# A change to a kernel

A Trainium2 kernel in Tile. Each change is traced through the code before it is run; then its result is given, and at the end why.

## The inputs

From the reference program:

~~~python
D_MODEL = 1024
BATCH = 1
SEQ = 512
DEPTH = 1
N_META = 16
GRID_W = 64
Q_BLOCK = 128
HEAD_DIM = 64
ROPE_THETA = 10000.0
EPS = 1e-6
A_HEADS = 8
A_KV_HEADS = 2
A_GROUP = A_HEADS // A_KV_HEADS
A_WIDTH = A_HEADS * HEAD_DIM
A_KV_WIDTH = A_KV_HEADS * HEAD_DIM
B_HEADS = 4
B_VDIM = 2 * HEAD_DIM
B_WIDTH = B_HEADS * B_VDIM
MIX_WIDTH = A_WIDTH + B_WIDTH
IN_WIDTH = A_WIDTH + 2 * A_KV_WIDTH + 3 * B_WIDTH
D_FF = -(-8 * D_MODEL // (3 * 256)) * 256
MLA_HEADS = 8
MLA_Q_RANK = 384
MLA_KV_RANK = 256
MLA_NOPE_DIM = 64
MLA_ROPE_DIM = 32
MLA_V_DIM = 64
MLA_QK_DIM = MLA_NOPE_DIM + MLA_ROPE_DIM
FOX_HEADS = 8
FOX_HEAD_DIM = 64
FOX_WIDTH = FOX_HEADS * FOX_HEAD_DIM
MIX_WIDTH_2 = MLA_HEADS * MLA_V_DIM + FOX_WIDTH
BLOCK_Q = 128
IN_SPLITS = (MLA_Q_RANK, MLA_KV_RANK, MLA_ROPE_DIM, FOX_WIDTH, FOX_WIDTH, FOX_WIDTH, FOX_HEADS)
IN_WIDTH_2 = sum(IN_SPLITS)
PEER_HEADS = 8
N_KEYS = 128
N_EXPERTS = N_KEYS * N_KEYS
PEER_QDIM = 256
PEER_HALF = PEER_QDIM // 2
def setup_inputs(seed=0):
    out = dict(first_inputs(seed))
    for name, value in second_inputs(seed + 1).items():
        if name != "x":
            out[name + "_2"] = value
    return out
def setup_inputs(seed=0):
    import zlib
    import numpy as np
    out = dict(_drawn_inputs(seed))
    spreads = {}
    factors = {'a_q_norm_g': 8.0,
     'a_k_norm_g': 8.0,
     'b_lambda_k1': 8.0,
     'b_lambda_q2': 8.0,
     'b_ada_2': 7.54,
     'norm1_g_2': 8.0,
     'mla_qa_g_2': 8.0,
     'mla_kva_g_2': 8.0,
     'w_uq_2': 2.899,
     'mla_q_g_2': 8.0,
     'mla_k_g_2': 8.0,
     'fox_q_g_2': 8.0,
     'fox_k_g_2': 8.0,
     'norm2_g_2': 8.0}
    for name, (base, spread) in spreads.items():
        noise = np.random.default_rng([zlib.crc32(name.encode()), seed]).standard_normal(out[name].shape)
        drawn = base * np.exp(spread * noise) if base else spread * noise
        out[name] = __import__('jax').numpy.asarray(drawn.astype(out[name].dtype))
    for name, factor in factors.items():
        out[name] = (out[name] * factor).astype(out[name].dtype)
    return out
~~~

## The kernel

This version passes the check below. Parts that the changes do not touch are left out, as marked.

~~~python
import math
from contextlib import ExitStack, contextmanager
import numpy as np
import concourse.bass as bass
import concourse.tile as tile
from concourse import mybir
F32 = mybir.dt.float32
F32R = mybir.dt.float32r
BF16 = mybir.dt.bfloat16
I32 = mybir.dt.int32
U32 = mybir.dt.uint32
AF = mybir.ActivationFunctionType
OP = mybir.AluOpType
AX = mybir.AxisListType
PSUM = bass.MemoryType.PSUM
DRAM = bass.MemoryType.DRAM
P = 128
NTOK = 512
NMETA = 16
# ... lines 20 to 25 stand in the diff
EARLY = 24
NS = 128
TD = NTOK - NS
NROW = 6
# ... lines 30 to 41 left out
_VECS = ["ga", "gf", "g1", "g2", "bada", "gqa", "gkva", "gsub", "foxq", "foxk", "mlaq", "mlak", "bf"]
_VW = {"ga": 8, "gf": 8, "g1": 8, "g2": 8, "bada": 48, "gqa": 3, "gkva": 2, "gsub": 1, "foxq": 1, "foxk": 1,
# ... lines 44 to 54 left out
def _arrays(i):
# ... lines 56 to 62 left out
    def heads(w, lo, n):
# ... lines 64 to 66 left out
    parts = [np.concatenate([ka, va], 1), qa]
# ... lines 68 to 84 left out
    parts = []
# ... lines 86 to 117 left out
    th = np.float32(10000.0)
# ... lines 119 to 133 left out
class Stream:
# ... lines 135 to 138 left out
        self.tiles, self.parts = {}, {}
        self.nraw, self.extra = 2, None
        self.left = {}
    def add(self, ap, widths, act=None, slow=0):
        first = len(self.pieces)
# ... lines 144 to 171 left out
    def pump(self, n=99):
        nc = self.nc
        self.load()
        while n > 0 and self.split < len(self.pieces):
            j = self.split
            e, off, w, act, slow = self.pieces[j]
            if sum(p[3] is None for p in self.pieces[self.freed:j]) >= self.depth or e >= self.loaded:
                break
            src = self.tiles[e][:, off:off + w]
            if act is not None:
                act(src)
                self.parts[j] = None
            else:
                hi = self.ring.tile([P, 1024], F32R, tag="wh", name="wh")
                lo = self.ring.tile([P, 1024], F32R, tag="wl", name="wl")
                nc.scalar.copy(out=hi[:, :w], in_=src)
                (nc.gpsimd if slow else nc.vector).tensor_tensor(out=lo[:, :w], in0=src, in1=hi[:, :w].bitcast(F32),
                                                                 op=OP.subtract)
                self.parts[j] = (hi, lo)
            self.left[e] -= 1
            self.split += 1
            n -= 1
            self.load()
    def get(self, j):
        while self.split <= j:
            before = self.split
            self.pump(1)
            assert self.split > before, (j, self.split, self.freed)
        return self.parts[j]
    def free(self, j):
        self.freed = max(self.freed, j)
        while self.freed < len(self.pieces) and self.pieces[self.freed][3] is not None and self.freed < self.split:
            self.freed += 1
def _merge(main, filler):
    free = 0.0
# ... lines 207 to 213 left out
    for _ in filler:
# ... lines 215 to 221 left out
def _run(gen):
    while True:
        try:
            next(gen)
        except StopIteration as e:
            return e.value
class Program:
# ... lines 229 to 246 left out
    def part(self, name):
        with self.tc.tile_pool(name="ph" + name, bufs=1) as self.ph:
            yield
    @contextmanager
    def banks(self, name, single, double=0):
        with ExitStack() as ctx:
            ent = lambda **k: ctx.enter_context(self.tc.tile_pool(space=PSUM, **k))
            self.psb = ent(name="psb" + name, bufs=single)
            if double:
                self.pss = ent(name="pss" + name, bufs=double)
            yield
    def slot(self, shape, dt=F32, name="m"):
        return self.mp.tile(shape, dt, tag="m", name=name)
    def pt(self, shape, dt=F32, name="pt"):
        return self.ptp.tile(shape, dt, tag="pt", name=name)
    def tmp(self, shape, dt=F32, name="p"):
        return self.pp.tile(shape, dt, tag="p", name=name)
# ... lines 264 to 267 left out
    def bank(self, shape=(P, 512), name="b"):
        return self.psb.tile(list(shape), F32, tag="b", name=name)
    def bank2(self, name="s2"):
        return self.pss.tile([P, 2, 512], F32, tag="s2", name=name)
# ... lines 272 to 286 left out
    def require(self, U, t):
        spare = self.spare
        while U.get("ready", 0) <= t:
            assert self.fill(), "the filler waits for what waits for it"
        self.spare = max(self.spare, min(spare, 0.0))
    def mm3(self, out, a, b, start, stop):
        mm = self.nc.tensor.matmul
        mm(out=out, lhsT=a[0], rhs=b[0], start=start, stop=False)
        mm(out=out, lhsT=a[0], rhs=b[1], start=False, stop=False)
        mm(out=out, lhsT=a[1], rhs=b[0], start=False, stop=stop)
# ... lines 297 to 299 left out
    def constants(self):
        nc, cp, d = self.nc, self.cp, self.d
        self.ident = cp.tile([P, P], F32, name="ident")
        self.identb = cp.tile([P, P], BF16, name="identb")
        self.maskb = cp.tile([P, P], BF16, name="maskb")
        self.ones = cp.tile([P, P], F32, name="ones")
        self.mhalf = cp.tile([P, 8], F32, name="mhalf")
        nc.vector.memset(self.ones, 1.0)
# ... lines 308 to 316 left out
        self.vt = cp.tile([P, nv], F32, name="vecs")
        nc.scalar.dma_start(out=self.vt, in_=d["vecs"])
        self.v, o = {}, 0
        for n in _VECS:
            self.v[n] = self.vt[:, o:o + _VW[n]]
            o += _VW[n]
        self.mod = cp.tile([P, 48], F32, name="mod")
# ... lines 324 to 336 stand in the diff
        self.rsqrt(r, v, n)
        return r
    def diag(self, r, n):
        dg = self.tmp([P, n * P], name="dg")
        self.nc.vector.tensor_tensor(out=dg.rearrange("p (i q) -> p i q", i=n),
                                     in0=self.ident.unsqueeze(1).to_broadcast([P, n, P]),
                                     in1=r[:, 0:n].unsqueeze(2).to_broadcast([P, n, P]), op=OP.mult)
        return dg
    def spread(self, r, n, ps):
        self.nc.tensor.matmul(out=ps[:, :n * P], lhsT=self.ones, rhs=self.diag(r, n), start=True, stop=True)
    def program(self):
        nc, d = self.nc, self.d
        self.st = st = Stream(nc, self.rawp, self.ringp, 5)
        ch = lambda name: [d[name][i] for i in range(d[name].shape[0])]
        two = [1024, 1024]
        self.pc = pc = {}
        pc["in"] = [st.add(a, two, slow=SLOW[0] if i > 2 else 0) for i, a in enumerate(ch("w_in"))][0]
        xts = [self.slot([P, 4, NKEY], name=f"xt{i}") for i in range(2)]
        self.constants()
        first = st.reserve(0)
        for i in range(2):
            s = slice(1024 * i, 1024 * i + 1024)
            nc.sync.dma_start(out=first[:, s], in_=d["w_in"][0][:, s])
            for j in range(0, 4, 2):
                nc.sync.dma_start(out=xts[i][:, j:j + 2],
                                  in_=d["xt"][i].rearrange("p (k t) -> p k t", k=4)[:, j:j + 2])
        pc["out"] = [st.add(a, two, slow=SLOW[1]) for a in ch("w_out")][0]
        gu, dn, ada = ch("w_gu"), ch("w_dn"), ch("w_ada")
        pc["gu"], pc["dn"] = {}, {}
        self.n_ada = 0
        na = 0
        for h in range(2):
            for f in range(FH):
                pc["gu"][h * FH + f] = st.add(gu[h * FH + f], two)
# ... lines 371 to 373 left out
            parts = [dn[5][:, 1024:2048]] * h + dn[6 * h:5 + 6 * h] + [dn[5][:, 0:1024]] * (1 - h)
            pc["dn"][h] = []
            for a in parts:
                j = st.add(a, two[:a.shape[1] // 1024])
                pc["dn"][h] += range(j, j + a.shape[1] // 1024)
# ... lines 379 to 382 left out
        pc["in2a"] = [st.add(a, two) for a in ch("w_in2a")][0]
        pc["in2f"] = [st.add(a, two, slow=SLOW[2]) for a in ch("w_in2f")][0]
        pc["mla"] = [st.add(a, [576, 512], slow=SLOW[3]) for a in ch("w_mla")]
        pc["o"] = [st.add(a, two, slow=SLOW[4]) for a in ch("w_o")][0]
        pc["pq"] = [st.add(a, two, slow=2) for a in ch("w_pq")][0]
        pu, pv = ch("pu"), ch("pv")
        pc["u"], pc["w"] = {}, {}
        for g in range(EARLY):
            pc["u"][g] = st.add(pu[g], two, slow=1)
# ... lines 392 to 396 left out
            early, late = early[2:], late[n:]
        for i, g in enumerate(self.order):
            n = self.order[i + 1] if i < 63 else 0
# ... lines 400 to 419 stand in the diff
    def x(self, k):
        return self.xr[k // 4][:, k % 4, :]
    def block1(self, xts):
        nc, st, d = self.nc, self.st, self.d
        ga = self.v["ga"]
        self.ah = [self.slot([P, 4, NKEY], F32R, name="ah") for _ in range(2)]
        self.al = [self.slot([P, 4, NKEY], F32R, name="al") for _ in range(2)]
# ... lines 427 to 430 left out
        xrow = [self.pt([P, 1024], name="xrow") for _ in range(5)]
# ... lines 432 to 434 left out
        for i in range(2):
            st.pump(1)
            for k in range(4 * i, 4 * i + 4):
                x = xts[i][:, k % 4, :]
                h, l = self.ah[i][:, k % 4, :], self.al[i][:, k % 4, :]
                nc.scalar.activation(out=h, in_=x, func=AF.Copy, scale=ga[:, k:k + 1])
                nc.vector.scalar_tensor_tensor(out=l, in0=x, scalar=ga[:, k:k + 1], in1=h.bitcast(F32),
                                               op0=OP.mult, op1=OP.subtract)
        self.tab = self.rotary_tables(*loads, self.slot)
        self.rs1 = self.ph.tile([P, 5], F32, name="rs1")
        self.rs1q = self.ph.tile([P, 5], F32, name="rs1q")
        nc.vector.memset(self.rs1, 1.0)
        s1, v = self.small(5), self.small(5)
        for i in range(5):
# ... lines 449 to 452 left out
            else:
                nc.scalar.activation(out=xrow[i][:n], in_=xrow[i][:n], func=AF.Square, accum_out=s1[:n, i:i + 1])
        for n, c in ((P, slice(0, 4)), (NMETA, slice(4, 5))):
# ... lines 456 to 460 left out
        A, B = {"nh": 8, "dv": 64}, [{"nh": 4, "dv": 128} for _ in range(2)]
        self.late = []
        self.mixed = {}
# ... lines 464 to 467 left out
        def filler():
# ... lines 469 to 472 left out
            st.pump()
            self.xr = [self.slot([P, 4, NTOK], name=f"xr{i}") for i in range(2)]
# ... lines 475 to 477 left out
            yield from self.since(32 + LAST1)
            yield from self.out_part(self.pc["out"], range(0, 4))
        self.filler = filler()
# ... lines 481 to 492 stand in the diff
            for j in range(2):
                self.mixed[k + 2 * i + j] = t[:, 0, j], t[:, 1, j]
    def lam(self, lv):
# ... lines 496 to 504 left out
        self.nlam = self.ph.tile([P, 1], F32, name="nlam")
        nc.vector.scalar_tensor_tensor(out=self.nlam, in0=e[:, 1:2], scalar=-lam0, in1=e[:, 0:1],
                                       op0=OP.add, op1=OP.subtract)
        self.gsub = self.ph.tile([P, 1], F32, name="gsubs")
# ... lines 509 to 517 left out
    def rotary_tables(self, tr, gn, new):
        nc = self.nc
        tab = new([P, 2, 2, 4, 64], name="tab")
        meta = self.ph.tile([NMETA, 1, 2, 1, 64], F32, tag="tabm", bufs=2, name="tabm")
        for n, t, tiles, qks in ((P, tab, slice(0, 4), range(2)), (NMETA, meta, slice(4, 5), range(1, 2))):
            m = tiles.stop - tiles.start
            for j, qk in enumerate(qks):
                for h in range(2):
                    g = gn[:n, qk, 32 * h:32 * h + 32].unsqueeze(1).to_broadcast([n, m, 32])
                    g2 = gn[:n, qk, 32 - 32 * h:64 - 32 * h].unsqueeze(1).to_broadcast([n, m, 32])
# ... lines 528 to 553 left out
    def products(self, ps, tok, n, first, width, per, last=False):
        st = self.st
        for k in range(8):
            hi, lo = st.get(first + k // per)
# ... lines 558 to 564 left out
    def head_sq(self, src, n, nh, w):
        nc = self.nc
        sq = self.tmp([P, nh, w], name="hsq")
# ... lines 568 to 579 left out
    def transposed(self, blocks, n, dst, tok, scale=None, rows=P):
        nc = self.nc
        nb = len(blocks)
        ps = self.bank((P, nb, P), name="tps")
# ... lines 584 to 586 left out
    def evac(self, hi, lo, ps, scale=None):
# ... lines 588 to 595 left out
    def proj1(self, U, unit, then={}):
        nc, st = self.nc, self.st
        first = self.pc["in"] + (0, 6, 12)[unit]
# ... lines 599 to 602 left out
        width = kw + dv
        per = 1024 // width
# ... lines 605 to 620 left out
        def keys(i, ps):
            n = P if i < 4 else NMETA
            ks = ps[:n, 0:kw].rearrange("p (h f) -> p h f", h=nk)
# ... lines 624 to 672 left out
    def tend(self, us):
        for e in self.late:
            e[0] += us
            if e[1][0][0] <= e[0]:
                e[1].pop(0)[1]()
        self.late = [e for e in self.late if e[1]]
        return us
# ... lines 680 to 693 left out
        ps = self.bank((P, 4, P), name="tp")
# ... lines 695 to 699 left out
        nc.scalar.copy(out=pt, in_=ps)
    def turn_back(self, os, k, t, scale=None):
        ps = self.bank((P, P), name="ot")
        self.nc.tensor.transpose(out=ps, in_=os, identity=self.ident)
        hi, lo = self.mixed[k]
        self.evac(hi[:, t * P:t * P + P], lo[:, t * P:t * P + P], ps, scale)
    def attend1(self, A, B):
# ... lines 707 to 710 left out
        at = [{} for _ in todo]
# ... lines 712 to 750 left out
        def values(i):
# ... lines 752 to 762 left out
            if u is None and k == 0:
                return
            e["os"] = os = self.ph.tile([P, P], F32, tag="os", bufs=4, name="os")
            if u is None:
# ... lines 767 to 770 left out
            else:
                nc.scalar.activation(out=os, in_=o, func=AF.Copy, scale=e["r"][:, 0:1])
                sq, e["ss"] = self.tmp([P, P], name="osq"), self.small(1)
                nc.scalar.activation(out=sq, in_=os, func=AF.Square, accum_out=e["ss"])
        def norm(i):
            if todo[i][3] is None:
                return
            e = at[i]
            v, r = self.small(1), self.small(1)
            nc.vector.tensor_scalar(out=v, in0=e["ss"], scalar1=1.0 / 128, scalar2=EPS, op0=OP.mult, op1=OP.add)
            self.rsqrt(r, v, 1)
            e["r"] = r
        def normed(i):
            if todo[i][3] is None:
                return
            e = at[i]
            nc.vector.tensor_scalar(out=e["os"], in0=e["os"], scalar1=e["r"], scalar2=None, op0=OP.mult)
        def back(i):
            U, t, h, u = todo[i]
            if u is None:
                if h % 2:
                    if h // 2 not in self.mixed:
                        self.mix_tiles(0, 2)
                    self.turn_back(at[i].pop("os"), h // 2, t)
            else:
                k = 4 + 2 * u + h
                if k not in self.mixed:
                    self.mix_tiles(4 + 2 * u)
# ... lines 799 to 822 stand in the diff
            nc.vector.scalar_tensor_tensor(out=x, in0=ps, scalar=gate[:, k:k + 1], in1=x, op0=OP.mult, op1=OP.add)
    def split_x(self, k, g):
        nc = self.nc
        h, l = self.ah[k // 4][:, k % 4, :], self.al[k // 4][:, k % 4, :]
# ... lines 827 to 859 stand in the diff
        if j == 0:
            self.cb = self.pt([P, 1024], name="cb")
            nc.scalar.activation(out=self.cb, in_=self.cr, func=AF.Silu)
            self.junk = self.pt([P, 1024], name="junk")
        self.n_ada += 1
        junk = self.junk
        nc.vector.scalar_tensor_tensor(out=junk, in0=src, scalar=1.0, in1=self.cb, op0=OP.mult, op1=OP.mult,
                                       accum_out=self.mod[:, j:j + 1])
        if j == 47:
# ... lines 869 to 874 stand in the diff
        nc.gpsimd.dma_start(out=self.cr, in_=bass.AP(tensor=a.tensor, offset=a.offset, ap=[[0, P], [1, 1024]]))
        for half in range(2):
            th = [self.slot([P, 4, NTOK], F32R, name="th") for _ in range(2)]
            tl = [self.slot([P, 4, NTOK], F32R, name="tl") for _ in range(2)]
            eh = [self.pt([P, 2, NTOK], F32R, name="eh") for _ in range(2)]
            el = [self.pt([P, 2, NTOK], F32R, name="el") for _ in range(2)]
            def part(a, e, f):
                return a[f // 4][:, f % 4] if f < 8 else e[(f - 8) // 2][:, (f - 8) % 2]
            def products(ps, j, k):
                hi, lo = st.get(j)
                s = slice(k * P, k * P + P)
                self.mm3(ps, (hi[:, s], lo[:, s]), (self.ah[k // 4][:, k % 4, :], self.al[k // 4][:, k % 4, :]),
                         k == 0, k == 7)
            def gated(f, pss):
                a = self.tmp([P, NTOK], name="gr")
                nc.vector.tensor_tensor(out=a, in0=pss[0], in1=rb, op=OP.mult)
# ... lines 891 to 893 left out
                nc.vector.tensor_tensor(out=t, in0=pss[1], in1=s_, op=OP.mult)
                h, l = part(th, eh, f), part(tl, el, f)
                nc.scalar.copy(out=h, in_=t)
                nc.vector.tensor_tensor(out=l, in0=t, in1=h.bitcast(F32), op=OP.subtract)
                st.pump(2)
            for f in range(FH):
                j = pc["gu"][half * FH + f]
                if half == 0 and f == 0:
                    four = [(self.bank(name="gu"), pc["gu"][i // 2] + i % 2) for i in range(4)]
                    for k in range(8):
                        for ps, i in four:
# ... lines 905 to 923 stand in the diff
                    pss = []
                    for which in range(2):
                        ps = self.bank(name="gu")
                        for k in range(8):
                            products(ps, j + which, k)
                        st.free(j + which + 1)
                        pss.append(ps)
                        st.pump(2)
                else:
                    continue
# ... lines 934 to 961 stand in the diff
        self.late = []
        self.compressed()
        U = [{} for _ in range(6)]
        self.mixed = {}
        self.at_step, self.spare = 0, 0.0
        t = [self.pt([P, 2, NTOK], F32R, name="mix") for _ in range(2)]
        for k in range(2):
            self.mixed[4 + k] = t[0][:, k], t[1][:, k]
        gate = mod[:, 16:24]
        def filler():
# ... lines 972 to 976 left out
            self.xr = [self.slot([P, 4, NTOK], name=f"xr{i}") for i in range(2)]
            for i in range(2):
                nc.scalar.dma_start(out=self.xr[i], in_=xd[i])
            st.pump()
            yield from self.out_part(self.pc["o"], range(4, 8), gate)
            yield from self.since(48 + LAST2)
            yield from self.out_part(self.pc["o"] + 4, range(0, 2), gate)
        self.filler = filler()
# ... lines 985 to 991 stand in the diff
        nc.gpsimd.dma_start(out=pi_, in_=d["pos"])
        pf = self.small(4)
        nc.vector.tensor_copy(out=pf, in_=pi_)
# ... lines 995 to 1005 left out
        c1, c2 = 6.25, 0.033203125
        c3 = 2 * math.pi - c1 - c2
        for w in range(2):
# ... lines 1009 to 1012 left out
            nc.vector.scalar_tensor_tensor(out=rr, in0=kk, scalar=-c2, in1=rr, op0=OP.mult, op1=OP.add)
# ... lines 1014 to 1019 left out
        for qk in range(2):
            for h in range(2):
                g = gn[:, qk, 16 * h:16 * h + 16].unsqueeze(1).to_broadcast([P, 4, 16])
                g2 = gn[:, qk, 16 - 16 * h:32 - 16 * h].unsqueeze(1).to_broadcast([P, 4, 16])
                nc.vector.tensor_tensor(out=self.tab2[:, qk, 0, :, 16 * h:16 * h + 16], in0=sc[:, 1], in1=g, op=OP.mult)
                o = self.tab2[:, qk, 1, :, 16 * h:16 * h + 16]
                if h:
                    nc.vector.tensor_tensor(out=o, in0=sc[:, 0], in1=g2, op=OP.mult)
                else:
                    nc.vector.scalar_tensor_tensor(out=o, in0=sc[:, 0], scalar=-1.0, in1=g2, op0=OP.mult, op1=OP.mult)
        self.gfox = self.ph.tile([P, 1], F32, name="gfox")
        nc.vector.tensor_tensor(out=self.gfox, in0=self.v["foxq"], in1=self.v["foxk"], op=OP.mult)
        self.gmla = self.ph.tile([P, 1], F32, name="gmla")
        nc.vector.memset(self.gmla, 1.0)
        nc.vector.tensor_tensor(out=self.gmla[0:64], in0=self.v["mlaq"][0:64], in1=self.v["mlak"][0:64], op=OP.mult)
    def compressed(self):
        nc, st = self.nc, self.st
        first = self.pc["in2a"]
        ch, cl = self.slot([P, 3, NTOK], F32R, name="cqh"), self.slot([P, 3, NTOK], F32R, name="cql")
        kv = self.slot([P, 2, 2, NTOK], F32R, name="ckv")
# ... lines 1040 to 1042 left out
        def done(b, ps):
            if b < 5:
                acc, j = (aq, b) if b < 3 else (ak, b - 3)
                dst = self.cq if b < 3 else self.ckv
                g = (self.v["gqa"] if b < 3 else self.v["gkva"])[:, j:j + 1]
                if j == 0:
                    nc.scalar.activation(out=acc, in_=ps, func=AF.Square)
                else:
                    sq = self.tmp([P, NTOK], name="csq")
                    nc.scalar.activation(out=sq, in_=ps, func=AF.Square)
                    nc.gpsimd.tensor_tensor(out=acc, in0=acc, in1=sq, op=OP.add)
# ... lines 1054 to 1071 stand in the diff
        nc = self.nc
        self.rq = self.rstd_cols([aq], 4, 384, "rq")
        self.rkv = self.rstd_cols([ak], 4, 256, "rkv")
        self.rq2 = self.ph.tile([P, 4], F32, name="rq2")
        nc.vector.scalar_tensor_tensor(out=self.rq2, in0=self.rq, scalar=1.0 / 96, in1=self.rq, op0=OP.mult, op1=OP.mult)
        self.rkv2 = self.ph.tile([P, 4], F32, name="rkv2")
        nc.vector.scalar_tensor_tensor(out=self.rkv2, in0=self.rkv, scalar=1.0 / 96, in1=self.rkv,
                                       op0=OP.mult, op1=OP.mult)
    def shared_key(self, kf):
        nc = self.nc
        ps = self.bank((P, 4, 40), name="kpt")
        for i in range(4):
            nc.tensor.transpose(out=ps[:, i, :], in_=kf[:, i * P:i * P + P], identity=self.ident[0:40, 0:40])
        self.kpr = self.ph.tile([P, 4, 32], F32, name="kpr")
        self.kss = self.ph.tile([P, 4], F32, name="kss")
        kcf = self.tmp([P, 4, 40], name="kc")
        nc.scalar.copy(out=kcf, in_=ps)
        kc = kcf[:, :, 0:32]
        sq = self.tmp([P, 4, 32], name="ksq")
        nc.vector.tensor_tensor(out=sq, in0=kc, in1=kc, op=OP.mult)
        nc.vector.reduce_sum(out=self.kss, in_=sq, axis=AX.X)
# ... lines 1093 to 1100 left out
    def forget(self, z):
# ... lines 1102 to 1104 left out
        nc.scalar.activation(out=e, in_=e, func=AF.Exp, scale=-1.0)
# ... lines 1106 to 1120 left out
    def forget_sums(self):
        nc, l, tri = self.nc, self.logs, self.tri
        ps = self.bank(name="fc")[0:8]
# ... lines 1124 to 1126 left out
        parts = self.slot([8, 6, NTOK], BF16, name="fparts")
# ... lines 1128 to 1142 left out
    def proj_fox(self, U, unit):
        nc, st = self.nc, self.st
        first = self.pc["in2f"] + 6 * unit
# ... lines 1146 to 1150 left out
        for i in range(8):
# ... lines 1152 to 1157 left out
            sq = self.head_sq(ps[:, 0:256].rearrange("p (h f) -> p h f", h=4), P, 4, 64)
# ... lines 1159 to 1173 left out
    def proj_mla(self, U, unit):
        nc, st = self.nc, self.st
        first = self.pc["mla"][unit]
# ... lines 1177 to 1183 left out
        for i in range(4):
# ... lines 1185 to 1198 left out
            sq = self.tmp([P, 320], name="hsq")
            nc.scalar.activation(out=sq, in_=pj[:, 0:320], func=AF.Square)
            qk = self.tmp([P, 2, 2, 96], name="qk")
            qs, ks = qk[:, 0], qk[:, 1]
# ... lines 1203 to 1232 left out
    def attend2(self, units):
# ... lines 1234 to 1236 left out
        at = [{} for _ in todo]
# ... lines 1238 to 1258 left out
        def exps(i):
            u, t, h = todo[i]
            e, k = at[i], h % 2
            s, nb = e.pop("s")
            n = (t + 1) * P
            e["sum"] = at[i - 1]["sum"] if k else self.small(2)
            e["p"] = self.tmp([P, n], name="prob")
            nc.scalar.activation(out=e["p"], in_=s, func=AF.Exp, bias=nb, accum_out=e["sum"][:, k:k + 1])
        def turn(i):
            u, t, h = todo[i]
            e, k = at[i], h % 2
            e["pt"] = at[i - 1]["pt"] if k else self.pt([P, 2, 4, P], name="pt")
            p = e.pop("p")
            ps = self.bank((P, 4, P), name="tp")
            for j in range(t + 1):
                nc.tensor.transpose(out=ps[:, j, :], in_=p[:, j * P:j * P + P], identity=self.ident)
            nc.scalar.copy(out=e["pt"][:, k, 0:t + 1, :], in_=ps[:, 0:t + 1, :])
        def values(i):
            u, t, h = todo[i]
            e, k = at[i], h % 2
            e["o"] = at[i - 1]["o"] if k else self.bank((P, 2, 64), name="ov")
# ... lines 1280 to 1282 left out
            if k:
                r = self.small(2)
                nc.vector.reciprocal(out=r, in_=e["sum"])
                e["os"] = self.ph.tile([P, P], F32, tag="os", bufs=3, name="os")
                nc.vector.tensor_tensor(out=e["os"].rearrange("p (a b) -> p a b", a=2), in0=e["o"],
                                        in1=r.unsqueeze(2).to_broadcast([P, 2, 64]), op=OP.mult)
        def back(i):
            u, t, h = todo[i]
            if h % 2:
                k = 4 + 2 * u + h // 2 if u < 2 else u - 2
                if k not in self.mixed:
                    self.mix_tiles(k - k % 2)
                self.turn_back(at[i]["os"], k, t)
# ... lines 1296 to 1302 stand in the diff
        for i in range(2):
            nc.scalar.dma_start(out=xe[i], in_=self.xr[i])
        self.iota = self.ph.tile([P, P], F32, name="iota")
        nc.gpsimd.iota(self.iota, pattern=[[1, P]], base=0, channel_multiplier=0, allow_small_or_imprecise_dtypes=True)
        self.iota16 = self.ph.tile([P, 8, 16], BF16, name="iota16")
# ... lines 1308 to 1311 left out
        keys = self.slot([P, 16, P], name="keys")
        nc.gpsimd.dma_start(out=keys, in_=d["keys"].rearrange("p (a n) -> p a n", a=16))
        self.hn = self.pt([P, 1024], name="hn")
        val = self.pt([P, 4, 16, 16], name="val")
        idx = self.pt([P, 4, 16, 16], U32, name="idx")
# ... lines 1317 to 1330 stand in the diff
            qp = self.tmp([P, NTOK], name="qp")
            nc.scalar.copy(out=qp, in_=pss[j])
            if j:
                self.halves(j - 1, prev, keys, val, idx)
# ... lines 1335 to 1339 left out
            prev = qp
            st.pump(2)
        last = (15, prev)
        early = self.early_u()
        self.rows = self.sparse()
# ... lines 1345 to 1353 stand in the diff
        for f in todo:
            f()
        nxt = None
        for i in range(64):
            self.ahead(i + 1)
            if i == 62:
                self.xr = [self.slot([P, 4, NTOK], name=f"xr{i}") for i in range(2)]
# ... lines 1361 to 1363 left out
            if i < 63:
                g = self.order[i + 1]
                if g >= EARLY:
                    nxt = self.weights(i + 1, _run(self.u_phase(g, self.tick)))
                    nxt[1][0]()
                elif nxt is None:
# ... lines 1370 to 1373 left out
            at = dict(zip((3, 5), todo[1:]))
            if i == 63:
                for _ in self.rows:
                    pass
                yt = [self.bank((P, 4, P), name="yt") for _ in range(2)]
# ... lines 1379 to 1381 left out
                for k in range(8):
                    self.finish(k, slice(0, NS), yt[k // 4][:, k % 4, 0:NS])
            if i < 62 and self.order[i + 2] < EARLY:
# ... lines 1385 to 1388 left out
                at[7] = at_end
            self.v_phase(i, w, at)
# ... lines 1391 to 1402 left out
        ps = self.bank((P, 4, P), name="hn")
        for k in range(4):
            nc.tensor.transpose(out=ps[:, k, :], in_=t[:, k, :], identity=self.ident)
        nc.scalar.copy(out=self.hn[:, i * 512:i * 512 + 512].rearrange("p (a b) -> p a b", a=4), in_=ps)
    def halves(self, j, qp, keys, val, idx):
        nc = self.nc
        ps = self.bank((P, 4, P), name="sc")
# ... lines 1410 to 1412 left out
        nc.scalar.copy(out=sc, in_=ps)
# ... lines 1414 to 1433 left out
    def fixed(self, ps, j, n=TD):
        hi, lo = self.st.get(j)
        for k in range(8):
            s = slice(k * P, k * P + P)
            self.mm3(ps[:, 0:n], (hi[:, s], lo[:, s]),
                     (self.ah[k // 4][:, k % 4, NTOK - n:], self.al[k // 4][:, k % 4, NTOK - n:]), k == 0, k == 7)
            yield 0.48
    def u_phase(self, g, tick=None):
        nc, st = self.nc, self.st
# ... lines 1443 to 1498 left out
    def dense_gates(self, t, ee, gt, first):
        nc = self.nc
        ps = self.bank((P, 3, P), name="et")
# ... lines 1502 to 1505 left out
        nc.scalar.copy(out=et[:, 0:3], in_=ps)
# ... lines 1507 to 1509 left out
        def ones(n):
# ... lines 1511 to 1546 left out
        add = nc.vector.tensor_tensor
        add(out=cand[:, :, 0:16], in0=s2, in1=s1[:, :, 0:1].to_broadcast([P, 8, 16]), op=OP.add)
# ... lines 1549 to 1551 left out
        add(out=cand[:, :, 72:80], in0=s1[:, :, 8:16], in1=s2[:, :, 0:1].to_broadcast([P, 8, 8]), op=OP.add)
# ... lines 1553 to 1667 left out
        nc, st = self.nc, self.st
# ... lines 1669 to 1711 left out
~~~

## The check

Each version is built for the chip and then run in the instruction-level simulator with its race detector on. The run must end, and the outputs must be finite and agree with the reference within bounds. A version can fail by a data race, a semaphore race, a deadlock, NaN or inf, wrong values, a read of memory that it has not written, or a refusal by the build. The simulator fills memory that was never written with NaN and refuses most reads of bytes that still belong to an earlier tile. Tile gives a tile its slot at its first write; tiles of one tag take their slots in the order in which the code first writes them, while other ready work may be reordered; a deadlock over slots is found when the kernel is built.

## Change 1, to the kernel above

~~~diff
--- before.py
+++ after.py
@@ -20,6 +20,8 @@
 NKEY = NTOK + NMETA
 HK = NKEY // 2
 EPS = 1e-6
+ALL = slice(0, NTOK)
+HALVES = (slice(0, 256), slice(256, 512))
 NF = 22
 FH = NF // 2
 NE2 = 128
@@ -324,13 +326,13 @@
     def row(self, lo, n):
         a = self.d["rows"][0:1, lo:lo + n]
         return bass.AP(tensor=a.tensor, offset=a.offset, ap=[[0, P], [1, n]])
-    def rstd_cols(self, acc, n, width, name, ps=None):
-        nc = self.nc
-        ps = self.bank((P, 4, 96), name="ssb") if ps is None else ps[:, 0, 0:384].rearrange("p (a b) -> p a b", a=4)
+    def rstd_cols(self, acc, n, width, name, first=0):
+        nc = self.nc
+        ps = self.bank((P, 4, 96), name="ssb")
         for i in range(n):
             for j, a in enumerate(acc):
-                nc.tensor.matmul(out=ps[:, i, :], lhsT=a[:, i * P:(i + 1) * P], rhs=self.ones[:, 0:96],
-                                 start=j == 0, stop=j == len(acc) - 1)
+                nc.tensor.matmul(out=ps[:, i, :], lhsT=a[:, (first + i) * P:(first + i + 1) * P],
+                                 rhs=self.ones[:, 0:96], start=j == 0, stop=j == len(acc) - 1)
         v = self.small(n)
         nc.vector.tensor_scalar(out=v, in0=ps[:, :n, 0], scalar1=1.0 / width, scalar2=EPS, op0=OP.mult, op1=OP.add)
         r = self.cp.tile([P, n], F32, name=name)
@@ -400,20 +402,18 @@
             if n >= EARLY:
                 pc["u"][n] = st.add(pu[n], two, slow=3)
             pc["w"][g] = st.add(pv[g], two, slow=3)
-        with ExitStack() as sb:
-            with self.banks("1", 4, 2):
-                with self.part("1"):
-                    self.block1(xts)
-                sb.enter_context(self.part("2"))
+        with self.part("1"), self.banks("1", 4, 2):
+            self.block1(xts)
+        with self.banks("2", 8):
+            with self.part("2"):
                 self.ffn()
-            if self.stop == "b1":
-                return self.dump()
-            with self.banks("2", 8):
+                if self.stop == "b1":
+                    return self.dump()
                 self.block2()
-        if self.stop == "b2":
-            return self.dump()
-        with self.part("3"), self.banks("3", 4, 2):
-            self.peer()
+                if self.stop == "b2":
+                    return self.dump()
+            with self.part("3"):
+                self.peer()
     def dump(self):
         for k in range(8):
             self.nc.sync.dma_start(out=self.out[k * P:(k + 1) * P, :], in_=self.x(k))
@@ -481,12 +481,6 @@
         self.weave(self.attend1(A, B), lambda i: SL1[0] if i < 32 else SL1[1] if i < 40 else SL1[2] if i < 48 else SL1[3])
         for _ in self.filler:
             pass
-        self.ah = [self.slot([P, 4, NTOK], F32R, name="ah") for _ in range(2)]
-        self.al = [self.slot([P, 4, NTOK], F32R, name="al") for _ in range(2)]
-        def done(k):
-            self.split_x(k, self.v["gf"])
-            self.square(k)
-        _run(self.out_part(self.pc["out"] + 4, range(4, 8), done=done))
     def mix_tiles(self, k, n=1):
         for i in range(n):
             t = self.slot([P, 2, 2, NTOK], F32R, name="mix")
@@ -799,24 +793,29 @@
                 self.turn_back(at[i].pop("os"), k, t, self.gsub)
         yield from _pipeline(len(todo), [(lambda i: turn(i, False, -1), 2), (scores, 0), (lambda i: turn(i, True, -2), 2),
                                          (exps, 0), (combine, 1), (values, 4), (norm, 5), (normed, 6), (back, LAST1)])
-    def out_part(self, first, ks, gate=None, done=None):
+    def out_part(self, first, ks, gate=None, done=None, parts=(ALL,), at={}):
         st = self.st
         per = 1024 // (len(ks) * P)
-        for dblk in range(8):
-            hi, lo = st.get(first + dblk // per)
-            ps = self.bank(name="po")
-            for n, k in enumerate(ks):
-                o = (dblk % per * len(ks) + n) * P
-                self.mm3(ps, (hi[:, o:o + P], lo[:, o:o + P]), self.mixed[k], n == 0, n == len(ks) - 1)
-                yield self.tend(0.65)
-            self.add_x(dblk, ps, gate)
-            if done:
-                done(dblk)
-            if dblk % per == per - 1:
-                st.free(first + dblk // per + 1)
-                st.pump(2)
-    def add_x(self, k, ps, gate):
-        nc, x = self.nc, self.x(k)
+        for i, c in enumerate(parts):
+            n_ = c.stop - c.start
+            for dblk in range(8):
+                hi, lo = st.get(first + dblk // per)
+                ps = self.bank(name="po")[:, 0:n_]
+                for n, k in enumerate(ks):
+                    o = (dblk % per * len(ks) + n) * P
+                    self.mm3(ps, (hi[:, o:o + P], lo[:, o:o + P]), [m[:, c] for m in self.mixed[k]],
+                             n == 0, n == len(ks) - 1)
+                    yield self.tend(3 * n_ / 2400)
+                self.add_x(dblk, ps, gate, c)
+                if done:
+                    done(dblk, c)
+                if dblk % per == per - 1 and i == len(parts) - 1:
+                    st.free(first + dblk // per + 1)
+                    st.pump(2)
+                if (i, dblk) in at:
+                    at[i, dblk]()
+    def add_x(self, k, ps, gate, c):
+        nc, x = self.nc, self.x(k)[:, c]
         if gate is None:
             nc.vector.tensor_tensor(out=x, in0=ps, in1=x, op=OP.add)
         else:
@@ -827,33 +826,57 @@
         nc.scalar.activation(out=h, in_=self.x(k), func=AF.Copy, scale=g[:, k:k + 1])
         nc.vector.scalar_tensor_tensor(out=l, in0=self.x(k), scalar=g[:, k:k + 1], in1=h.bitcast(F32),
                                        op0=OP.mult, op1=OP.subtract)
-    def square(self, k):
-        nc = self.nc
-        sq = (self.pt if k in (0, 7) else self.tmp)([P, NTOK], name="xsq")
-        nc.scalar.activation(out=sq, in_=self.x(k), func=AF.Square)
-        if k == 0:
-            self.acc = [sq]
-        elif k == 7:
-            self.acc.append(sq)
+    def square(self, k, c):
+        nc = self.nc
+        if k in (0, 7):
+            if c.start == 0:
+                self.acc = self.acc + [self.pt([P, NTOK], name="xsq")] if k else [self.pt([P, NTOK], name="xsq")]
+            sq = self.acc[-1][:, c]
         else:
-            nc.gpsimd.tensor_tensor(out=self.acc[0], in0=self.acc[0], in1=sq, op=OP.add)
-    def modulated(self, g, shift, scale, name):
-        nc = self.nc
-        gs = self.ph.tile([P, 8], F32, name=name + "g")
+            sq = self.tmp([P, NTOK], name="xsq")[:, c]
+        nc.scalar.activation(out=sq, in_=self.x(k)[:, c], func=AF.Square)
+        if k not in (0, 7):
+            acc = self.acc[0][:, c]
+            nc.gpsimd.tensor_tensor(out=acc, in0=acc, in1=sq, op=OP.add)
+    def norm(self, g, shift, scale, name):
+        nc = self.nc
+        gs = self.cp.tile([P, 8], F32, name=name + "g")
         nc.vector.scalar_tensor_tensor(out=gs, in0=scale, scalar=1.0, in1=g, op0=OP.add, op1=OP.mult)
-        r = self.rstd_cols(self.acc, 4, 1024, name + "r")
-        rb = self.bank(name="rb")
-        self.spread(r, 4, rb)
         self.ah = [self.slot([P, 4, NTOK], F32R, name="ah") for _ in range(2)]
         self.al = [self.slot([P, 4, NTOK], F32R, name="al") for _ in range(2)]
-        for k in range(8):
-            t = self.tmp([P, NTOK], name="ht")
-            nc.vector.scalar_tensor_tensor(out=t, in0=self.x(k), scalar=gs[:, k:k + 1], in1=rb,
+        r, rb = {}, {}
+        def sums(h):
+            r[h] = self.rstd_cols(self.acc, 2, 1024, f"{name}r{h}", 2 * h)
+        def spread(h):
+            rb[h] = self.bank(name="rb")[:, 0:256]
+            self.spread(r[h], 2, rb[h])
+        def block(k, h):
+            c = HALVES[h]
+            t = self.tmp([P, 256], name="ht")
+            nc.vector.scalar_tensor_tensor(out=t, in0=self.x(k)[:, c], scalar=gs[:, k:k + 1], in1=rb[h],
                                            op0=OP.mult, op1=OP.mult)
-            h, l = self.ah[k // 4][:, k % 4, :], self.al[k // 4][:, k % 4, :]
-            nc.scalar.activation(out=h, in_=t, func=AF.Identity, bias=shift[:, k:k + 1])
-            nc.vector.scalar_tensor_tensor(out=l, in0=t, scalar=shift[:, k:k + 1], in1=h.bitcast(F32),
+            hi, lo = self.ah[k // 4][:, k % 4, c], self.al[k // 4][:, k % 4, c]
+            nc.scalar.activation(out=hi, in_=t, func=AF.Identity, bias=shift[:, k:k + 1])
+            nc.vector.scalar_tensor_tensor(out=lo, in0=t, scalar=shift[:, k:k + 1], in1=hi.bitcast(F32),
                                            op0=OP.add, op1=OP.subtract)
+        return sums, spread, block
+    def first_products(self, norm, pss, first):
+        sums, spread, block = norm
+        for h in range(2):
+            c = HALVES[h]
+            for k in range(8):
+                block(k, h)
+                s = slice(k * P, k * P + P)
+                for b, ps in enumerate(pss):
+                    hi, lo = self.st.get(first + b)
+                    self.mm3(ps[:, c], (hi[:, s], lo[:, s]), [a[k // 4][:, k % 4, c] for a in (self.ah, self.al)],
+                             k == 0, k == 7)
+                if h == 0 and k == 1:
+                    sums(1)
+                if h == 0 and k == 4:
+                    spread(1)
+        self.st.free(first + len(pss))
+        self.st.pump(3)
     def ada_piece(self, src):
         nc = self.nc
         j = self.n_ada
@@ -869,6 +892,12 @@
             nc.vector.tensor_tensor(out=self.mod, in0=self.mod, in1=self.v["bada"], op=OP.add)
     def ffn(self):
         nc, st, pc = self.nc, self.st, self.pc
+        self.ah = [self.slot([P, 4, NTOK], F32R, name="ah") for _ in range(2)]
+        self.al = [self.slot([P, 4, NTOK], F32R, name="al") for _ in range(2)]
+        def done(k, c):
+            self.split_x(k, self.v["gf"])
+            self.square(k, c)
+        _run(self.out_part(self.pc["out"] + 4, range(4, 8), done=done))
         rb = self.pt([P, NTOK], name="rbf")
         self.cr = self.pt([P, 1024], name="cr")
         a = self.d["c"]
@@ -905,19 +934,18 @@
                             products(ps, i, k)
                     st.free(pc["gu"][1] + 2)
                     st.pump(2)
-                    aside = self.bank2()
-                    dg = self.diag(self.rstd_cols(self.acc, 4, 1024, "rf", aside), 4)
+                    dg = self.diag(self.rstd_cols(self.acc, 4, 1024, "rf"), 4)
                     continue
                 elif half == 0 and f == 2:
-                    pss = self.bank2()
-                    pss = [pss[:, i] for i in range(2)]
+                    pss = [self.bank(name="gu") for _ in range(2)]
                     for which in range(2):
                         for k in range(8):
                             products(pss[which], j + which, k)
                         st.free(j + which + 1)
                         st.pump(2)
-                    nc.tensor.matmul(out=aside[:, 1], lhsT=self.ones, rhs=dg, start=True, stop=True)
-                    nc.scalar.copy(out=rb, in_=aside[:, 1])
+                    rb_ps = self.bank(name="rb")
+                    nc.tensor.matmul(out=rb_ps, lhsT=self.ones, rhs=dg, start=True, stop=True)
+                    nc.scalar.copy(out=rb, in_=rb_ps)
                     gated(0, [ps for ps, _ in four[0:2]])
                     gated(1, [ps for ps, _ in four[2:4]])
                 elif half or f > 2:
@@ -934,28 +962,38 @@
                 gated(f, pss)
                 if half == 0 and f == 2:
                     self.trig2()
-            b = 0
-            for dblk in range(8):
-                ps = self.bank(name="dn")
+            def down(ps, dblk, c, last):
                 for f in range(FH):
-                    hi, lo = st.get(pc["dn"][half][b // 8])
+                    b = dblk * FH + f
+                    j = pc["dn"][half][b // 8]
+                    hi, lo = st.get(j)
                     s = slice((b % 8) * P, (b % 8) * P + P)
-                    self.mm3(ps, (hi[:, s], lo[:, s]), (part(th, eh, f), part(tl, el, f)), f == 0, f == FH - 1)
-                    b += 1
-                    if b % 8 == 0:
-                        st.free(pc["dn"][half][b // 8 - 1] + 1)
+                    self.mm3(ps[:, c], (hi[:, s], lo[:, s]), (part(th, eh, f)[:, c], part(tl, el, f)[:, c]),
+                             f == 0, f == FH - 1)
+                    if b % 8 == 7 and last:
+                        st.free(j + 1)
                         if dblk < 7:
                             st.pump(2)
-                t = self.tmp([P, NTOK], name="dr")
-                nc.vector.tensor_tensor(out=t, in0=ps, in1=rb, op=OP.mult)
-                (nc.gpsimd if dblk < 6 else nc.vector).tensor_tensor(out=self.x(dblk), in0=self.x(dblk), in1=t, op=OP.add)
+                t = self.tmp([P, NTOK], name="dr")[:, c]
+                nc.vector.tensor_tensor(out=t, in0=ps[:, c], in1=rb[:, c], op=OP.mult)
+                x = self.x(dblk)[:, c]
+                (nc.gpsimd if dblk < 6 else nc.vector).tensor_tensor(out=x, in0=x, in1=t, op=OP.add)
                 if half == 1:
-                    self.square(dblk)
+                    self.square(dblk, c)
+            for dblk in range(6 if half else 8):
+                down(self.bank(name="dn"), dblk, ALL, True)
+        ps = {dblk: self.bank(name="dn") for dblk in (6, 7)}
+        for dblk in (6, 7):
+            down(ps[dblk], dblk, HALVES[0], False)
+        self.norm1 = self.norm(self.v["g1"], self.mod[:, 0:8], self.mod[:, 8:16], "n1")
+        down(ps[6], 6, HALVES[1], True)
+        self.norm1[0](0)
+        down(ps[7], 7, HALVES[1], True)
+        self.norm1[1](0)
         st.pump()
     def block2(self):
         nc, st, d = self.nc, self.st, self.d
         mod = self.mod
-        self.modulated(self.v["g1"], mod[:, 0:8], mod[:, 8:16], "n1")
         xd = self.dr.tile([2, P, 4, NTOK], F32, name="xd")
         for i in range(2):
             nc.scalar.dma_start(out=xd[i], in_=self.xr[i])
@@ -985,7 +1023,10 @@
         self.weave(self.attend2(U), lambda i: 2.0 if i < 16 else 1.4)
         for _ in self.filler:
             pass
-        _run(self.out_part(self.pc["o"] + 6, range(2, 4), gate, self.square))
+        self.norm2 = self.norm(self.v["g2"], mod[:, 24:32], mod[:, 32:40], "n2")
+        sums, spread, _ = self.norm2
+        _run(self.out_part(self.pc["o"] + 6, range(2, 4), gate, self.square, HALVES,
+                           {(1, 3): lambda: sums(0), (1, 7): lambda: spread(0)}))
     def trig2(self):
         nc, d = self.nc, self.d
         pi_ = self.small(4, I32)
@@ -1054,18 +1095,15 @@
                 self.evac(dst[0][:, j], dst[1][:, j], ps, g)
             else:
                 nc.scalar.activation(out=kf, in_=ps[0:40, :], func=AF.Identity, bias=self.v["bf"][0:40])
-        for grp in ((0, 1, 2), (3, 4, 5)):
-            pss = [self.bank(name="c2") for _ in grp]
-            for k in range(8):
-                s = slice(k * P, k * P + P)
-                for b, ps in zip(grp, pss):
-                    hi, lo = st.get(first + b)
-                    self.mm3(ps, (hi[:, s], lo[:, s]),
-                             (self.ah[k // 4][:, k % 4, :], self.al[k // 4][:, k % 4, :]), k == 0, k == 7)
-            st.free(first + grp[-1] + 1)
-            st.pump(3)
-            for b, ps in zip(grp, pss):
-                done(b, ps)
+        pss = [self.bank(name="c2") for _ in range(5)]
+        self.first_products(self.norm1, pss, first)
+        for b, ps in enumerate(pss):
+            done(b, ps)
+        ps = self.bank(name="c2")
+        _run(self.fixed(ps, first + 5, NTOK))
+        st.free(first + 6)
+        st.pump(3)
+        done(5, ps)
         self.late.append([0.0, [(5.0, lambda: self.compressed_rstd(aq, ak)), (7.0, lambda: self.shared_key(kf)),
                                 (14.0, self.forget_sums)]])
     def compressed_rstd(self, aq, ak):
@@ -1296,7 +1334,6 @@
         yield from _pipeline(len(todo), [(turn, 3), (scores, 0), (exps, 0), (values, 5), (back, LAST2)])
     def peer(self):
         nc, st, d, pc = self.nc, self.st, self.d, self.pc
-        self.modulated(self.v["g2"], self.mod[:, 24:32], self.mod[:, 32:40], "n2")
         self.gd = self.dr.tile([TD // 32, 2, P, 64, 32], F32, name="gd")
         self.sd = self.dr.tile([EARLY, P, 2 * TD], F32, name="sd")
         xe = self.dr.tile([2, P, 4, NTOK], F32, name="xe")
@@ -1317,14 +1354,9 @@
         prev = None
         for j in range(16):
             if j == 0:
-                pss = [self.bank(name="qp") for _ in range(2)]
-                for k in range(8):
-                    s = slice(k * P, k * P + P)
-                    for b in range(2):
-                        hi, lo = st.get(pc["pq"] + b)
-                        self.mm3(pss[b], (hi[:, s], lo[:, s]),
-                                 (self.ah[k // 4][:, k % 4, :], self.al[k // 4][:, k % 4, :]), k == 0, k == 7)
-            elif j >= 2:
+                pss = [self.bank(name="qp") for _ in range(4)]
+                self.first_products(self.norm2, pss, pc["pq"])
+            elif j >= 4:
                 pss.append(self.bank(name="qp"))
                 _run(self.fixed(pss[j], pc["pq"] + j, NTOK))
             st.free(pc["pq"] + j + 1)
@@ -1345,9 +1377,7 @@
         self.due = 0.0
         self.gates_of, self.acts_of, self.loaded = {}, {}, -1
         _merge(self.gates(val, idx, last, keys), early)
-        self.yres = [self.bank2(name="yres") for _ in range(2)]
-        self.yres = [t[:, i, 0:TD] for t in self.yres for i in range(2)]
-        self.yres += [self.bank(name="yres")[:, 0:TD] for _ in range(2)]
+        self.yres = [self.bank(name="yres")[:, 0:TD] for _ in range(6)]
         self.yacc = [self.tmp([P, TD], name="yacc") for _ in range(2)]
         st.widen(lambda: self.slot([P, 2048], name="raw3"))
         w, todo = self.weights(0, self.acts_of.pop(0))
~~~

### Trace

1. The diff, hunk by hunk.
- Constants `ALL` and `HALVES` (two 256-column slices) are added.
- `rstd_cols` loses `ps` and gains `first`; it always takes a bank of tag "b".
- The block structure changes: banks "1" (4 single, 2 double) cover block1, and banks "2" (8 single) cover ffn, block2 and peer.
- The last four head blocks of the first output projection move from block1 to `ffn`.
- `out_part` takes column parts and an `at` table of callbacks, and `add_x` a column slice `c`.
- `square` takes a column slice `c` and works on `self.acc` through `self.acc[-1]`.
- `modulated` becomes `norm`, returning `sums`, `spread` and `block`; `first_products` is new.
- The end of `ffn` splits blocks 6 and 7 into halves; block2's last `out_part` runs with `HALVES`.
- `compressed` and `peer` use `first_products` with 5 and 4 banks; `yres` becomes six single banks.

2. PSUM budget. At `ffn`, `four` holds 4 banks, `rstd_cols` one, `pss` two and `rb_ps` one: 8 in all, and the `rstd_cols` bank is released after `v` is read. In `compressed`, `rb[0]` holds one, `pss` five, the bank of `sums(1)` one and `rb[1]` one, again 8. The first writes follow code order: rb0, the five at k=0, ssb at k=1, rb1 at k=4. None waits on something that comes after it. In peer the count is 4 + 1 + 1 + 1 = 7, and later 6 for `yres` leaves 2. No cycle over banks appears in printed lines.

3. Do two column halves in one bank damage each other's sums? In `first_products`, `h` is the outer loop, so for each `ps` all eight k of columns 0:256 finish (`k == 7`) before the start at h=1, k=0. The Trainium skill's PSUM page says a starting matmul clears the bits of the whole bank in the written quadrants, but not the data. The first group adds nothing after that, so its sums stay. `down` does the same: `HALVES[0]` of blocks 6 and 7 ends at f=10, then `HALVES[1]` starts. Bank 6's first half is also read into `t` before then. This is sound.

4. Does the stream hold enough pieces? `Stream(..., 5)` gives depth 5. `compressed` holds pieces first to first+4; splitting the fifth sees 4 held, below 5. In the tail of `down`, blocks 6 and 7 cover b = 66 to 87, pieces 8, 9 and 10, held through the first pass and freed at b = 71, 79 and 87 with `last` true. Pieces 0 to 7 were freed before. Peer holds four. `load` is left out, so its part cannot be checked here.

5. `sums(h)` with `first = 2 * h`: lhsT columns (2h+i)·128, so h=1 reads columns 256 to 511; outputs `ps[:, 0]` and `ps[:, 1]`, read as `ps[:, :2, 0]`. `spread` writes `ps[:, :256]` into a 256-wide slice. Shapes agree, and the names n1r0, n1r1, n2r0 and n2r1 differ.

6. `square` in `ffn`, first use: `done(k, c)` with c = ALL. At k=0, `c.start == 0` and k is 0, so `self.acc` becomes a list of one fresh tile, A0, and `self.acc[-1]` is A0. For k = 1 to 6, A0 gains the squares. At k=7 a second tile A1 is appended and written. All 512 columns of both are written. `rstd_cols` for "rf" then reads valid data.

7. `square` in the second half of `ffn`: dblk 0 to 5 run with ALL, so A0 is written over all 512 columns at dblk 0. Block 6 with `HALVES[0]` adds to columns 0:256. Block 7 with `HALVES[0]` appends A1 and writes its first half. Block 6 with `HALVES[1]` adds to A0's second half; block 7 with `HALVES[1]` has `c.start == 256`, so no new tile, and `self.acc[-1]` is A1: its second half is written. `sums(0)` comes after both first halves, `sums(1)` after everything. The first norm is right.

8. `square` in block2: does the same code hold when block 0 itself comes in halves? The call is `out_part(self.pc["o"] + 6, range(2, 4), gate, self.square, HALVES, ...)`. In `out_part` the outer loop is `for i, c in enumerate(parts)`, the inner one `for dblk in range(8)`, so the order is (0,0) to (0,7), then (1,0) to (1,7).
- (0,0): `c.start == 0`, k=0: `self.acc = [B0]`, `B0[:, 0:256]` is written.
- (0,1) to (0,6): `B0[:, 0:256]` gains the squares.
- (0,7): `self.acc = [B0, B1]`, `B1[:, 0:256]` is written.
- (0,7) is followed by (1,0): k=0 is in `(0, 7)`, `c.start` is 256, so no tile is made, and `sq = self.acc[-1][:, c]`. The last entry is now B1, so the square of block 0 goes to `B1[:, 256:512]`.
- (1,1): `acc = self.acc[0][:, c]` is `B0[:, 256:512]`, and `nc.gpsimd.tensor_tensor(out=acc, in0=acc, in1=sq, op=OP.add)` reads it.

9. Who wrote `B0[:, 256:512]` before that? Only the branch for k in `(0, 7)` writes without reading, and at k=0 it wrote columns 0:256 of B0 and later 256:512 of B1. Nothing else names `self.acc[0]` between the calls. B0 is a fresh `self.pt` tile, so the complete second half still holds whatever an earlier "pt" tile left, such as the transposed probabilities of `attend2`, or nothing. The read at (1,1) is certain on every schedule, since the order of the loops is fixed in Python. (1,7) then overwrites block 0's square in B1, so the sum would also lack block 0.

10. The rest of peer. `keys` is written before the new `ah` and `al`; the "m" slot count is left out, so its total cannot be formed. `sums(1)` in `first_products` would read the bad half, but later than (1,1). `add_x` with c slices `self.x(k)[:, c]` consistently, and `gate[:, k:k + 1]` is unchanged.

11. Weighing. The bank counts, the PSUM groups and the stream's depth close on printed lines. The fault is in `square`: with halves outermost, `self.acc[-1]` at k=0 of the second half means the tile of block 7, and the first tile's second half is read unwritten by GpSimd. The "pt" slots have been used by many earlier tiles, so the expected stop is a refused read of stale bytes, ahead of any NaN or wrong value at the output. A refusal by the build over unseen pool sizes is the smaller possibility.

Verdict before the run: it reads memory that it has not written, or goes out of bounds (chance of passing: 3 in 100).

### Result

The version read memory that it had not written, or went out of bounds.

~~~text
RuntimeError: Attempt to read data for sbuf tensor xsq_10082 (id: 1633) accessed memory that's potentially conflicting with
  - mix_6762 (line 263, 
~~~

## Trying a fix

Steps 8 and 9 found this: `xsq_10082` is the first accumulator, read at (1,1). Line 263, after the two added constants, is the `return` of `pt`, so `mix_6762` is an earlier "pt" tile there, rather than step 9's probabilities. The message is cut after that line number.

~~~diff
--- before.py
+++ after.py
@@ -832,5 +832,5 @@
             if c.start == 0:
                 self.acc = self.acc + [self.pt([P, NTOK], name="xsq")] if k else [self.pt([P, NTOK], name="xsq")]
-            sq = self.acc[-1][:, c]
+            sq = self.acc[k // 7][:, c]
         else:
             sq = self.tmp([P, NTOK], name="xsq")[:, c]
~~~

For k = 0 and 7, `k // 7` is 0 and 1, so block 0 writes each half of the first tile and block 7 each half of the second, whichever loop is outermost. The calls in `ffn` keep their targets. No tile or bank is added. The remaining risk is a fault that the stop hid in peer, whose late `sums(1)` has not yet run. Chance of passing: 83 in 100.

The patched version passed the check.

The pass confirms that both halves of both accumulators are now written before they are read; the patched version was not run on a chip. The patch cures the fault: it adds no wait or tile and keeps the column halves whole. The printed code shows no other read through a last-entry index.

## Why change 1 failed

The rule that decides the case is the check's own: the simulator refuses most reads of bytes that still belong to an earlier tile. Before the change `square` took whole rows, with `self.acc = [sq]` at block 0 and `append` at block 7, so no index could slip.

A run on a chip would also give wrong values: by the code, block 7 overwrites block 0's square and stale data enters `sums(1)` (not run).

The trace in hindsight. Steps 8 and 9 decided it, by walking (0,7), (1,0) and (1,1) in `out_part`'s real order. Recounted: 4 + 1 + 2 + 1 and 1 + 5 + 1 + 1 banks both make 8; b = 66 to 87 falls in pieces 8 to 10, freed at 71, 79 and 87.

Step 9's example of the earlier tile, "such as the transposed probabilities of `attend2`", was only an example: the printed part of the message names a `mix` tile, and the rest of the message is cut. Step 4 rests on left-out lines of `Stream`, and step 10 leaves the `m` slot count open.

The failing run shows that this version was built, which settles step 11's doubt about a refusal by the build. The patched version's pass supports steps 2 to 7 in the simulator only. The trace named no second fault, and none showed.

To carry over. When a routine called per block is made to run per column part, walk its calls in the new loop order across the boundary between parts, and check that state picked by position, such as `self.acc[-1]`, still names the tile meant. Check it for each caller, since the second half of `ffn` splits only blocks 6 and 7, while block2 splits block 0 too.
